# A change to a kernel

A Trainium2 kernel in raw Bass. Each change is traced through the code before it is run; then its result is given, and at the end why.

## The inputs

From the reference program:

~~~python
D_MODEL = 2048
BATCH = 1
SEQ = 256
DEPTH = 2
CHUNK = 64
EXPAND = 2
D_INNER = EXPAND * D_MODEL
HEAD_DIM = 128
N_HEADS = D_INNER // HEAD_DIM
N_LEFT_CHUNKS = 8
BAND = (N_LEFT_CHUNKS + 1) * CHUNK
REL_CLIP = 256
N_REL = 2 * REL_CLIP + 1
Q_BLOCK = 128
N_A_LAYERS = DEPTH // 2
N_B_LAYERS = DEPTH - N_A_LAYERS
EPS = 1e-6
NEG_INF = -1e30
N_META = 16
D_MIX = D_MODEL
CONV_W = D_MIX // 4
CONV_K = 31
HEAD_DIM_2 = 64
N_HEADS_2 = (D_MIX // 2) // HEAD_DIM_2
N_KV = 4
GROUP = N_HEADS_2 // N_KV
ATT_W = N_HEADS_2 * HEAD_DIM_2
KV_W = N_KV * HEAD_DIM_2
WINDOW = 128
BLOCK = 128
ROT_DIM = HEAD_DIM_2 // 4
ROPE_THETA = 500000.0
LRU_W = D_MIX // 4
LRU_HEADS = 8
LRU_HEAD_DIM = LRU_W // LRU_HEADS
LRU_CONV_K = 4
LRU_C = 8.0
IN_WIDTHS = (CONV_W, CONV_W, CONV_W,
             ATT_W, KV_W, KV_W, ATT_W,
             LRU_W, LRU_W)
IN_TOTAL = sum(IN_WIDTHS)
OUT_IN = CONV_W + ATT_W + LRU_W
LN_EPS = 1e-5
DEEPNORM_ALPHA = (2.0 * DEPTH) ** 0.25
NEG_INF_2 = -1e30
def setup_inputs(seed=0):
    out = dict(first_inputs(seed))
    for name, value in second_inputs(seed + 1).items():
        if name != "x":
            out[name + "_2"] = value
    return out
def setup_inputs(seed=0):
    import zlib
    import numpy as np
    out = dict(_drawn_inputs(seed))
    spreads = {}
    factors = {'a_norm': 8.0,
     'a_rel_bias': 8.0,
     'kv_norm': 8.0,
     'f_w': 2.912,
     'b_norm': 8.0,
     'final_norm': 2.888,
     'ln_in_g_2': 2.863,
     'conv_dw_b_2': 8.0,
     'conv_ln_g_2': 52.633,
     'conv_ln_b_2': 52.553,
     'conv_pw_b_2': 38.531,
     'attn_sinks_2': 48.367,
     'lru_conv_b_2': 8.0,
     'lru_ba_2': 200.0,
     'lru_bx_2': 64.0,
     'ln_in_b_2': 4.008}
    for name, (base, spread) in spreads.items():
        noise = np.random.default_rng([zlib.crc32(name.encode()), seed]).standard_normal(out[name].shape)
        drawn = base * np.exp(spread * noise) if base else spread * noise
        out[name] = __import__('jax').numpy.asarray(drawn.astype(out[name].dtype))
    for name, factor in factors.items():
        out[name] = (out[name] * factor).astype(out[name].dtype)
    return out
~~~

## The kernel

This version passes the check below. Parts that the changes do not touch are left out, as marked.

~~~python
from contextlib import ExitStack
import concourse.bass as bass
from concourse import mybir
import numpy as np
F32 = mybir.dt.float32
F32R = mybir.dt.float32r
ALU = mybir.AluOpType
ACT = mybir.ActivationFunctionType
AX_X = mybir.AxisListType.X
P = 128
D = 2048
KT = D // P
S = 256
META = 16
T = S + META
INNER = 4096
HEADS = INNER // P
PAIRS = HEADS // 2
UNIT_N = 256
PIECES = 4
PK = KT // PIECES
QKVG = 4
OUT_N = D // UNIT_N
EPS = 1e-6
LN_EPS = 1e-5
NEG = -1e30
SCALE = float(P) ** -0.5
CHUNK = 64
REL = 513
UNITS_ATT = QKVG * PAIRS
UNITS_OUT = 2 * OUT_N
UNIT0 = {"A": 0, "B": UNITS_ATT + UNITS_OUT}
OUTPUT0 = {"A": 0, "B": UNITS_ATT + OUT_N}
DEPTH = 2
HD = 64
HEADS_2 = 16
PAIRS_2 = HEADS_2 // 2
KV_HEADS = 4
ROT = 16
TAPS = 31
TAPS_PADDED = 33
CT = 4
COL = {"val": 0, "glu": 512, "c_gate": 1024, "q": 1536, "k": 2560, "v": 2816, "a_gate": 3072, "r_x": 4096,
# ... lines 44 to 46 left out
LAYER_VECTORS = ["ln_post_g", "ln_post_b", "conv_dw_b", "conv_ln_g", "conv_ln_b", "conv_pw_b", "lru_conv_b", "lru_ba",
                 "lru_bx", "lru_lambda", "lru_conv_w"]
VEC = {"ln_post_g": 0, "ln_post_b": 16, "conv_dw_b": 32, "conv_ln_g": 36, "conv_ln_b": 40, "conv_pw_b": 44,
       "lru_conv_b": 48, "lru_ba": 52, "lru_bx": 56, "lru_lambda": 60, "lru_conv_w": 64}
VEC_ROWS = 80
CONV_ROWS = TAPS * CT
CONV_D = CT * P
ALPHA = (2.0 * DEPTH) ** 0.25
LRU_C = 8.0
# ... lines 56 to 101 left out
    def __init__(self, tensor):
        self.tensor, self.at = tensor, 0
    def take(self, *shape):
        n = int(np.prod(shape))
        flat = self.tensor[:, self.at:self.at + n]
        self.at += n
        assert self.at <= self.tensor.shape[1], self.at
        if len(shape) == 1:
            return flat
        names = "abc"[:len(shape)]
        sizes = {x: s for x, s in zip(names, shape)}
        return flat.rearrange(f"p ({' '.join(names)}) -> p {' '.join(names)}", **sizes)
class Steps:
    def __init__(self, engine, sem):
        self.engine, self.sem, self.base, self.done = engine, sem, 0, 0
    def start(self, base):
        self.base, self.done = base, 0
    def __call__(self, instruction):
        instruction.then_inc(self.sem, 1)
        self.done += 1
        self.engine.wait_ge(self.sem, self.base + self.done)
VECTORS = ["a_norm", "b_norm", "kv_norm", "final_norm", "ln_in_g_2", "ln_in_b_2"]
def build_program(nc, io, const_at):
    with ExitStack() as ctx:
        def sb(name, shape, dt=F32):
            return ctx.enter_context(nc.sbuf_tensor(name, shape, dt))
        def sem(name):
            return ctx.enter_context(nc.semaphore(name))
# ... lines 130 to 138 left out
        proj = ctx.enter_context(nc.psum_tensor("proj", [P, 4, 512], F32))
        ps_s = ctx.enter_context(nc.psum_tensor("ps_s", [P, 2, 512], F32))
        ps_t = ctx.enter_context(nc.psum_tensor("ps_t", [P, 2, 512], F32))
        cum_dram = nc.dram_tensor("cumulative_log_forget", (HEADS, S), F32).ap()
        ident, ones = consts[:, 0:P], consts[:, P:2 * P]
        x1 = x_res[:, :, META:T]
        h_kv = operand[:, 0:KT * 512].rearrange("p (k n) -> p k n", n=512)
        h_q = operand[:, KT * 512:2 * KT * 512].rearrange("p (k n) -> p k n", n=512)
        gated = operand[:, 0:2 * KT * 512].rearrange("p (k n) -> p k n", n=512)
        one = Region(scratch)
        og = one.take(HEADS, S)
# ... lines 150 to 160 left out
        rstd, rstd_column = norm_rstd[:, 0:S], norm_rstd[:, S:S + 2]
# ... lines 162 to 168 left out
        before = p_t.rearrange("p a b -> p (a b)")
        vec_rows = before[:, 0:P]
        gate, gate_t, gate_u = (before[:, P + 2 * HEADS * n:P + 2 * HEADS * (n + 1)]
                                .rearrange("p (t h) -> p t h", t=2) for n in range(3))
# ... lines 173 to 176 left out
        fw_hi = sb("fw_hi", [P, KT, HEADS], F32R)
        fw_lo = sb("fw_lo", [P, KT, HEADS], F32R)
# ... lines 179 to 238 left out
        x_turned = sem("x_turned")
        x_copied = sem("x_copied")
# ... lines 241 to 251 left out
        h_split = sem("h_split")
# ... lines 253 to 278 left out
        og_done = sem("og_done")
        og_hi = sem("og_hi")
        og_split = sem("og_split")
# ... lines 282 to 360 left out
        phases = ("A", "B")
        def gain(vector, k):
            column = VECTORS.index(vector) * KT + k
            return gains[:, column:column + 1]
        pair0 = {"A": 0, "B": PAIRS}
# ... lines 366 to 368 left out
            def load_unit(unit, w, row0, column):
                for s in range(PIECES):
                    sp.wait_ge(pieces_split, unit * PIECES + s + 1)
                    rows = w[row0 + s * PK * P:row0 + (s + 1) * PK * P, :]
                    src = rows.rearrange("(k p) n -> p k n", p=P)[:, :, bass.ds(column, UNIT_N)]
                    sp.dma_start(w_raw[:, s], src).then_inc(raw_landed[s], 16)
# ... lines 375 to 430 left out
            def load_rows(unit, w, row0, column):
                for s in range(PIECES):
                    sp.wait_ge(pieces_split, unit * PIECES + s + 1)
                    rows = w[bass.ds(row0 + s * PK * P, PK * P), :]
                    src = rows.rearrange("(k p) n -> p k n", p=P)[:, :, bass.ds(column, UNIT_N)]
                    sp.dma_start(w_raw[:, s], src).then_inc(raw_landed[s], 16)
# ... lines 437 to 507 left out
            def affine_half(n, g, b):
                for c in range(4):
                    pool.wait_ge(ln_scaled, 4 * n + c + 1)
                    rows = slice(4 * c + 2, 4 * c + 4)
                    over_rows = [a[:, rows].unsqueeze(2).to_broadcast([P, 2, T]) for a in (g, b)]
                    pool.tensor_tensor(x_res[:, rows, :], x_res[:, rows, :], over_rows[0], ALU.mult).then_inc(affine_scaled, 1)
                    pool.wait_ge(affine_scaled, 4 * n + c + 1)
                    pool.tensor_tensor(x_res[:, rows, :], x_res[:, rows, :], over_rows[1], ALU.add).then_inc(affine_pool, 1)
# ... lines 516 to 539 left out
                def tap_of(column):
                    return vec[:, column:column + CT].unsqueeze(2).to_broadcast([P, CT, T])
# ... lines 542 to 554 left out
        def _(act):
            act.sem_inc(s_added, 1)
            act.sem_inc(o_2_taken, 1)
            def split_hi(unit, s):
                piece = unit * PIECES + s
                act.wait_ge(raw_landed[s], 16 * unit + 16)
                act.wait_ge(pieces_used, piece + 1)
                act.activation(w_hi[:, s], w_raw[:, s], ACT.Copy).then_inc(hi_ready, 1)
            def copy_half(last_unit, output, bank):
                act.wait_ge(pieces_used, PIECES * (last_unit + 2))
                act.wait_ge(proj_free, output + 2)
                act.activation(part, proj[:, 2 * bank:2 * bank + 2, S:512], ACT.Copy).then_inc(half_copied, 1)
            def root_of(n):
                act.wait_ge(mean_ready, n + 1)
                act.activation(norm_root, norm_mean, ACT.Sqrt).then_inc(root_ready, 1)
            def h_his(vector, dst, pairs):
                for pair_of_tiles in pairs:
                    for k in (2 * pair_of_tiles, 2 * pair_of_tiles + 1):
                        m = act.activation(dst[:, k, 0:S], x1[:, k, :], ACT.Identity, scale=gain(vector, k))
                    m.then_inc(h_hi, 1)
            act.wait_ge(consts_in, 16 * (5 + len(VECTORS) + 3))
            act.activation(fw_hi[:], fw, ACT.Copy).then_inc(fw_hi_ready, 1)
            for s in range(PIECES):
                split_hi(0, s)
            for j in range(KT // 2):
                act.wait_ge(x_copied, j + 1)
                if j == 0:
                    act.wait_ge(vec_copied, 1)
                h_his("a_norm", h_q, (j,))
                if j >= 1:
                    act.wait_ge(sumsq_ready, j)
                act.activation(squares, x1[:, 2 * j:2 * j + 2, :], ACT.Square).then_inc(squared, 1)
            def pair(phase, i, last):
                n = pair0[phase] + i
                unit = UNIT0[phase] + QKVG * i
                output = OUTPUT0[phase] + QKVG * i
                for s in range(PIECES):
                    split_hi(unit + 2, s)
                copy_half(unit + 1, output + 1, 1)
                for s in range(PIECES):
                    split_hi(unit + 3, s)
                copy_half(unit + 2, output + 2, 0)
                split_hi(unit + 4, 0)
                split_hi(unit + 4, 1)
                act.wait_ge(negmax_ready, n + 1)
                for h in range(2):
                    for t, (a, b) in enumerate(((0, P), (P, 384))):
                        act.activation(scores[:, h, a:b], scores[:, h, a:b], ACT.Exp, bias=row_max[:, t, h:h + 1],
                                       accum_out=row_sum[:, t, h:h + 1]).then_inc(exp_done, 1)
                split_hi(unit + 4, 2)
                split_hi(unit + 4, 3)
                copy_half(unit + 3, output + 3, 1)
                act.wait_ge(turned, n + 1)
                act.activation(p_t, ps_t[:, :, 0:384], ACT.Copy).then_inc(pt_ready, 1)
                act.wait_ge(scaled, QKVG * n + 4)
                act.activation(tanh_g, g_t, ACT.Tanh).then_inc(tanh_done, 1)
                if not last:
                    for s in range(PIECES):
                        split_hi(unit + 5, s)
                    copy_half(unit + 4, output + 4, 0)
            def gated_hi(og0, c):
                act.wait_ge(og_done, og0 + 2 * c + 3)
                act.activation(gated[:, 4 * c:4 * c + 4, 0:S], og[:, 4 * c:4 * c + 4, :], ACT.Copy).then_inc(og_hi, 1)
            for phase in phases:
                r = phases.index(phase)
                if phase == "B":
                    h_his("b_norm", h_q, range(0, 4))
                root_of(r)
                if phase == "B":
                    h_his("b_norm", h_q, range(4, 8))
                    act.wait_ge(gate_exp_in, 1)
                    act.activation(gate_t, gate_u, ACT.Exp, scale=-1.0).then_inc(gate_exp, 1)
                for s in range(PIECES):
                    split_hi(UNIT0[phase] + 1, s)
                copy_half(UNIT0[phase], OUTPUT0[phase], 0)
                with act.Fori(0, PAIRS - 1) as i:
                    pair(phase, i, False)
                pair(phase, PAIRS - 1, True)
                unit = UNIT0[phase] + UNITS_ATT
                og0 = pair0[phase]
                gated_hi(og0, 0)
                for c in range(8):
                    if c < 7:
                        gated_hi(og0, c + 1)
                    split_hi(unit + 1 + c // 4, c % 4)
                def out_update(phase, j, bank):
                    unit = UNIT0[phase] + UNITS_ATT + 2 * j
                    output = OUTPUT0[phase] + UNITS_ATT + j
                    copy_half(unit + 1, output, bank)
                    act.wait_ge(x_updated, 8 * phases.index(phase) + j + 1)
                    act.activation(squares, x1[:, bass.ds(2 * j, 2), :], ACT.Square).then_inc(squared, 1)
                out_update(phase, 0, 0)
                with act.Fori(0, (OUT_N - 2) // 2) as m:
                    for jj in range(2):
                        j = 2 * m + 1 + jj
                        u = unit + 2 * j
                        for half in range(2):
                            for s in range(PIECES):
                                split_hi(u + 1 + half, s)
                        out_update(phase, j, (1 + jj) % 2)
                j = OUT_N - 1
                u = unit + 2 * j
                for s in range(PIECES):
                    split_hi(u + 1, s)
                if phase == "A":
                    act.wait_ge(pieces_used, PIECES * (u + 2))
                for s in range(PIECES):
                    if phase == "A":
                        h_his("kv_norm", h_kv, (2 * s, 2 * s + 1) if s < 3 else (6,))
                    split_hi(u + 2, s)
                out_update(phase, j, 1)
                if phase == "A":
                    h_his("kv_norm", h_kv, (7,))
            root_of(2)
            def layer_norm(n, g, b):
                act.wait_ge(ln_summed, n + 1)
                act.activation(ln_mu, ps_t[:, 0, 0:T], ACT.Copy, scale=1.0 / D).then_inc(ln_mu_ready, 1)
                for c in range(4):
                    act.wait_ge(centred, 4 * n + c + 1)
                    if c >= 2:
                        act.wait_ge(ln_sq_used, 4 * n + c - 1)
                    act.activation(ln_sq[c % 2], x_res[:, 4 * c:4 * c + 4, :], ACT.Square).then_inc(ln_squared, 1)
                act.wait_ge(ln_mean_ready, n + 1)
                act.activation(ln_root, ln_mean, ACT.Sqrt).then_inc(ln_root_ready, 1)
                for c in range(4):
                    act.wait_ge(ln_scaled, 4 * n + c + 1)
                    for k in (4 * c, 4 * c + 1):
                        m = act.activation(x_res[:, k, :], x_res[:, k, :], ACT.Identity, scale=g[:, k:k + 1], bias=b[:, k:k + 1])
                    m.then_inc(affine_act, 1)
            g, b = (gains[:, VECTORS.index(v) * KT:(VECTORS.index(v) + 1) * KT] for v in ("ln_in_g_2", "ln_in_b_2"))
            layer_norm(0, g, b)
            def copy_output(unit, output, bank, dst, scale=1.0):
                act.wait_ge(pieces_used, PIECES * (unit + 2))
                act.wait_ge(proj_free, output + 2)
                act.activation(dst, proj[:, 2 * bank:2 * bank + 2, 0:T], ACT.Copy, scale=scale).then_inc(proj_free, 1)
            def hi_of(dst, src):
                act.activation(dst, src, ACT.Copy).then_inc(y_hi_ready, 1)
            with act.Fori(0, DEPTH) as l:
                u0 = UNIT_2 + UNITS_2 * l
                o0 = OUTPUT_2 + OUTPUTS_2 * l
                for c in range(4):
                    act.wait_ge(affine_act, 4 * l + c + 1)
                    act.wait_ge(affine_pool, 4 * l + c + 1)
                    act.activation(in_hi[:, 4 * c:4 * c + 4, :], x_res[:, 4 * c:4 * c + 4, :], ACT.Copy).then_inc(in_hi_ready, 1)
                act.wait_ge(exp_lam_in, l + 1)
                act.activation(small[:, 1, :], small[:, 0, :], ACT.Exp, scale=-1.0).then_inc(exp_lam, 1)
# ... lines 701 to 712 left out
                def exponentials(n):
                    act.wait_ge(neg_max_ready, n + 1)
                    for h in range(2):
                        act.activation(s2[:, h, 0:145], s2[:, h, 0:145], ACT.Exp, bias=neg_max[:, 0, h:h + 1],
                                       accum_out=sums_2[:, 0, h:h + 1])
                        act.activation(s2[:, h, 145:418], s2[:, h, 145:418], ACT.Exp, bias=neg_max[:, 1, h:h + 1],
                                       accum_out=sums_2[:, 1, h:h + 1])
                        m = act.activation(sm[0:META, h, :], sm[0:META, h, :], ACT.Exp, bias=neg_max[0:META, 2, h:h + 1],
                                           accum_out=sums_2[0:META, 2, h:h + 1])
                    m.then_inc(exp_2_done, 1)
                def attention_turn(kv, u, j, dst_of):
                    for e in range(2):
                        n = PAIRS_2 * l + 2 * kv + e
                        split_hi(u + e + 1, 0)
                        if e == 1:
                            act.wait_ge(o_2_done, n + 1)
                            act.activation(att[:, bass.ds(2 * kv, 1), :], ps_t[:, 0:1, 0:T], ACT.Copy).then_inc(o_2_taken, 1)
                            copy_output(u, j, 0, *dst_of(0))
                        exponentials(n)
                        for s in range(1, PIECES):
                            split_hi(u + e + 1, s)
                        act.wait_ge(turned_2, n + 1)
                        act.activation(pt2, ps_t[:, :, 0:384], ACT.Copy).then_inc(pt2_ready, 1)
                    copy_output(u + 1, j + 1, 1, *dst_of(1))
                    act.wait_ge(o_2_done, n + 2)
# ... lines 738 to 743 left out
                def gate_tanhs(count, src):
                    if count:
                        act.wait_ge(gate_used, 5 * l + count)
                    act.activation(tanh_2, src, ACT.Tanh).then_inc(gate_tanh, 1)
# ... lines 748 to 826 left out
        def _(pe):
            pe.sem_inc(pieces_used, PIECES)
            pe.sem_inc(o_2_done, 1)
            def multiply(unit, bank, rhs, first=True, last=True, chunk_wait=None):
                for s in range(PIECES):
                    pe.wait_ge(pieces_split, unit * PIECES + s + 1 + PIECES)
                    if chunk_wait is not None:
                        chunk_wait(s)
                    for kk in range(PK):
                        k = s * PK + kk
                        for t in range(2):
                            cols = slice(t * P, (t + 1) * P)
                            end = k == KT - 1
                            pe.matmul(proj[:, 2 * bank + t, :], w_hi[:, s, kk, cols], rhs[:, k, :],
                                      start=first and k == 0, stop=False)
                            m = pe.matmul(proj[:, 2 * bank + t, 0:S], w_lo[:, s, kk, cols], rhs[:, k, 0:S],
                                          start=False, stop=last and end)
                    m.then_inc(pieces_used, 1)
            def norm_sum(n, ready):
                pe.wait_ge(sumsq_ready, ready)
                pe.matmul(ps_t[:, 0, 0:S], ones, sumsq[:, 0, :], start=True, stop=False)
                pe.matmul(ps_t[:, 0, 0:S], ones, sumsq[:, 1, :], start=False, stop=True)
                for t in range(2):
                    for a in range(2):
                        m = pe.matmul(ps_t[:, 1, t:t + 1], sumsq[:, a, t * P:(t + 1) * P], ones[:, 0:1], start=a == 0, stop=a == 1)
                m.then_inc(norm_summed, 1)
# ... lines 853 to 856 left out
            for j in range(KT // 2):
                if j >= 4:
                    pe.wait_ge(x_copied, j - 3)
                for kk in range(2):
                    for t in range(2):
# ... lines 862 to 864 left out
                m.then_inc(x_turned, 1)
            def pair(phase, i, last):
                n = pair0[phase] + i
                unit = UNIT0[phase] + QKVG * i
                output = OUTPUT0[phase] + QKVG * i
                other = h_q if phase == "A" else h_kv
                pe.wait_ge(proj_free, output + 2)
                multiply(unit + 1, 1, other)
                pe.wait_ge(proj_free, output + 3)
                multiply(unit + 2, 0, other)
                pe.wait_ge(scaled, QKVG * n + 2)
                pe.wait_ge(og_done, n + 1)
                for h in range(2):
                    pe.matmul(ps_s[:, h, 0:P], q_t[:, h, 0:P], k_t[:, h, 0:P], start=True, stop=True)
                    m = pe.matmul(ps_s[:, h, P:384], q_t[:, h, P:S], k_t[:, h, :], start=True, stop=True)
                m.then_inc(scores_done, 1)
                multiply(unit + 3, 1, h_q)
                pe.wait_ge(scaled, QKVG * n + 3)
                pe.wait_ge(p_ready, n + 1)
                for h in range(2):
                    for c in range(3):
                        pe.transpose(ps_t[:, h, c * P:(c + 1) * P], scores[:, h, (0, P, 2 * P)[c]:(0, P, 2 * P)[c] + P], ident)
                    for t in range(2):
                        m = pe.transpose(ps_s[:, h, t * P:(t + 1) * P], v_t[:, h, t * P:(t + 1) * P], ident)
                m.then_inc(turned, 1)
                if not last:
                    pe.wait_ge(proj_free, output + 5)
                    multiply(unit + 4, 0, h_q)
                    values(n)
            def values(n):
                pe.wait_ge(pt_ready, n + 1)
                pe.wait_ge(v_tok_ready, n + 1)
                for h in range(2):
                    pe.matmul(ps_s[:, h, 0:S], v_tok[:, h, 0:P], p_t[:, h, 0:S], start=True, stop=False)
                    m = pe.matmul(ps_s[:, h, P:S], v_tok[:, h, P:S], p_t[:, h, S:384], start=False, stop=True)
                m.then_inc(o_done, 1)
            def gates():
                pe.wait_ge(fw_split, 1)
                for t in range(2):
                    for k in range(KT):
                        hi = h_kv[:, k, t * P:(t + 1) * P]
                        lo = h_kv[:, k, S + t * P:S + (t + 1) * P]
                        pe.matmul(ps_s[:, 0, t * HEADS:(t + 1) * HEADS], hi, fw_hi[:, k, :], start=k == 0, stop=False)
                        pe.matmul(ps_s[:, 0, t * HEADS:(t + 1) * HEADS], hi, fw_lo[:, k, :], start=False, stop=False)
                        m = pe.matmul(ps_s[:, 0, t * HEADS:(t + 1) * HEADS], lo, fw_hi[:, k, :], start=False, stop=k == KT - 1)
                m.then_inc(z_done, 1)
            def running_sums():
                pe.wait_ge(logf_ready, 1)
                pe.matmul(ps_s[:, 0, 0:HEADS], tri, gate[:, 0, :], start=True, stop=True)
                pe.matmul(ps_s[:, 0, HEADS:2 * HEADS], ones, gate[:, 0, :], start=True, stop=False)
                pe.matmul(ps_s[:, 0, HEADS:2 * HEADS], tri, gate[:, 1, :], start=False, stop=True)
                pe.matmul(ps_s[0:HEADS, 1, 0:P], gate[:, 0, :], tri, start=True, stop=True)
                pe.matmul(ps_s[0:HEADS, 1, P:S], gate[:, 0, :], ones, start=True, stop=False)
                pe.matmul(ps_s[0:HEADS, 1, P:S], gate[:, 1, :], tri, start=False, stop=True).then_inc(cum_done, 1)
            for phase in phases:
                r = phases.index(phase)
                if phase == "B":
                    pe.wait_ge(h_split, 2 * KT // 2)
                    gates()
                norm_sum(r, 8 * (r + 1))
                h0 = 0 if phase == "A" else KT
                pe.wait_ge(proj_free, OUTPUT0[phase] + 1)
                multiply(UNIT0[phase], 0, h_q, chunk_wait=lambda s: pe.wait_ge(h_split, h0 + 2 * s + 2))
                if phase == "B":
                    running_sums()
                with pe.Fori(0, PAIRS - 1) as i:
                    pair(phase, i, False)
                pair(phase, PAIRS - 1, True)
                def halves(j, bank, peeled=False):
                    unit = UNIT0[phase] + UNITS_ATT + 2 * j
                    pe.wait_ge(proj_free, OUTPUT0[phase] + UNITS_ATT + j + 1)
                    def first_wait(s):
                        if s == 1:
                            values(pair0[phase] + PAIRS - 1)
                        pe.wait_ge(og_split, 8 * r + s + 1)
                    multiply(unit, bank, gated[:, 0:KT], last=False, chunk_wait=first_wait if peeled else None)
                    wait = (lambda s: pe.wait_ge(og_split, 8 * r + 4 + s + 1)) if peeled else None
                    multiply(unit + 1, bank, gated[:, KT:2 * KT], first=False, chunk_wait=wait)
                halves(0, 0, peeled=True)
                with pe.Fori(0, (OUT_N - 2) // 2) as m:
# ... lines 945 to 952 left out
            def layer_norm_sums(n, summable):
                pe.wait_ge(ln_summable, summable)
                pe.matmul(ps_t[:, 0, 0:T], ones, ln_sums[:, 0, :], start=True, stop=False)
                pe.matmul(ps_t[:, 0, 0:T], ones, ln_sums[:, 1, :], start=False, stop=True).then_inc(ln_summed, 1)
                for c in range(4):
                    pe.wait_ge(ln_squared, 4 * n + c + 1)
                    for k in range(4):
                        m = pe.matmul(ps_t[:, 1, 0:T], ones, ln_sq[c % 2][:, k, :], start=c + k == 0, stop=c + k == 6)
                    m.then_inc(ln_sq_used, 1)
            layer_norm_sums(0, 1)
            def products(bank, t, s, kk, cols, hi, lo, first, last):
                out = proj[:, 2 * bank + t, 0:T]
                pe.matmul(out, w_hi[:, s, kk, cols], hi, start=first, stop=False)
                pe.matmul(out, w_hi[:, s, kk, cols], lo, start=False, stop=False)
                return pe.matmul(out, w_lo[:, s, kk, cols], hi, start=False, stop=last)
            def multiply_piece(unit, bank, s, hi, lo, chunk_wait=None):
                pe.wait_ge(pieces_split, unit * PIECES + s + 1 + PIECES)
                if chunk_wait is not None:
                    chunk_wait(s)
                for kk in range(PK):
                    k = s * PK + kk
                    for t in range(2):
                        m = products(bank, t, s, kk, slice(t * P, (t + 1) * P), hi[:, k, :], lo[:, k, :], k == 0, k == KT - 1)
                m.then_inc(pieces_used, 1)
            def multiply_2(unit, output, bank, hi, lo, chunk_wait=None):
                pe.wait_ge(proj_free, output + 1)
                for s in range(PIECES):
                    multiply_piece(unit, bank, s, hi, lo, chunk_wait)
            with pe.Fori(0, DEPTH) as l:
                u0 = UNIT_2 + UNITS_2 * l
# ... lines 983 to 987 left out
                for j in range(U_K):
                    wait = (lambda s: pe.wait_ge(in_split, 4 * l + s + 1)) if j == 0 else None
                    multiply_2(u0 + j, o0 + j, j % 2, in_hi, in_lo, wait)
                multiply_2(u0 + U_K, o0 + U_K, 0, in_hi, in_lo)
# ... lines 992 to 1013 left out
                def turn_probabilities(n):
                    pe.wait_ge(p_2_ready, n + 1)
                    pe.wait_ge(o_2_taken, n + 1)
                    for h in range(2):
                        pe.transpose(ps_t[:, h, 0:P], s2[:, h, META:144], ident)
                        pe.transpose(ps_t[:, h, P:2 * P], s2[:, h, 162:290], ident)
                        pe.transpose(ps_t[:, h, 2 * P:3 * P], s2[:, h, 290:418], ident)
                        pe.transpose(ps_s[0:META, h, 0:META], sm[0:META, h, 0:META], ident[0:META, 0:META])
                        pe.transpose(ps_s[0:META, h, META:144], s2[:, h, 0:META], ident)
                        m = pe.transpose(ps_s[0:META, h, 144:T], s2[:, h, 146:162], ident)
                    m.then_inc(turned_2, 1)
                def head_values(n):
                    pe.wait_ge(pt2_ready, n + 1)
                    pe.wait_ge(ptm_ready, n + 1)
                    for h in range(2):
                        out = ps_t[HD * h:HD * h + HD, 0, :]
                        pe.matmul(out[:, 0:T], v_now[0:META, 0, :], ptm[0:META, h, :], start=True, stop=False)
                        pe.matmul(out[:, META:T], v_now[:, 1, :], pt2[:, h, 0:2 * P], start=False, stop=False)
                        m = pe.matmul(out[:, META + P:T], v_now[:, 2, :], pt2[:, h, 2 * P:3 * P], start=False, stop=True)
                    m.then_inc(o_2_done, 1)
# ... lines 1034 to 1112 left out
        def _(dve):
# ... lines 1114 to 1118 left out
            def split_lo(unit, s):
                dve.wait_ge(hi_ready, unit * PIECES + s + 1)
                dve.tensor_tensor(w_lo[:, s], w_raw[:, s], w_hi[:, s].bitcast(F32), ALU.subtract).then_inc(pieces_split, 1)
            def take_output(output, bank, dst):
                dve.wait_ge(half_copied, output + 1)
                dve.tensor_tensor(dst, proj[:, 2 * bank:2 * bank + 2, 0:S], part, ALU.add).then_inc(proj_free, 1)
            def take_scaled(output, bank, dst, scale=1.0):
                take_output(output, bank, dst)
                dve.wait_ge(proj_free, output + 3)
                dve.scalar_tensor_tensor(dst, dst, scale, rstd.unsqueeze(1).to_broadcast([P, 2, S]), ALU.mult, ALU.mult)\
                   .then_inc(scaled, 1)
            def refine(rstd, mean, spare):
                step(dve.tensor_tensor(spare, mean, rstd, ALU.mult))
                step(dve.scalar_tensor_tensor(spare, spare, -0.5, rstd, ALU.mult, ALU.mult))
                return dve.scalar_tensor_tensor(rstd, spare, 1.5, rstd, ALU.add, ALU.mult)
            def mean_squares(n):
                dve.wait_ge(norm_summed, n + 1)
                dve.tensor_scalar(norm_mean[:, 0:S], ps_t[:, 0, 0:S], 1.0 / D, EPS, ALU.mult, ALU.add)
                dve.tensor_scalar(norm_mean[:, S:S + 2], ps_t[:, 1, 0:2], 1.0 / D, EPS, ALU.mult, ALU.add).then_inc(mean_ready, 1)
            def reciprocal_of_root(n):
                dve.wait_ge(root_ready, n + 1)
                step(dve.reciprocal(norm_rstd, norm_root))
                refine(norm_rstd, norm_mean, norm_spare).then_inc(rstd_ready, 1)
                dve.wait_ge(rstd_ready, n + 1)
            def h_los(first, vector, dst, pairs):
                for pair_of_tiles in pairs:
                    dve.wait_ge(h_hi, first + pair_of_tiles + 1)
                    for k in (2 * pair_of_tiles, 2 * pair_of_tiles + 1):
                        m = dve.scalar_tensor_tensor(dst[:, k, S:512], x1[:, k, :], gain(vector, k),
                                                     dst[:, k, 0:S].bitcast(F32), ALU.mult, ALU.subtract)
                    m.then_inc(h_split, 1)
            dve.memset(eps[:, 0:1], EPS).then_inc(dve_step, 1)
            dve.memset(eps[:, 1:2], LN_EPS).then_inc(dve_step, 1)
# ... lines 1152 to 1154 left out
            dve.wait_ge(fw_hi_ready, 1)
            dve.tensor_tensor(fw_lo[:], fw, fw_hi[:].bitcast(F32), ALU.subtract).then_inc(fw_split, 1)
            for s in range(PIECES):
                split_lo(0, s)
# ... lines 1159 to 1161 left out
            for j in range(KT // 2):
                dve.wait_ge(x_turned, j + 1)
                dve.tensor_copy(x1[:, 2 * j:2 * j + 2, :], proj[:, j % 4, :].rearrange("p (k s) -> p k s", k=2))\
                   .then_inc(x_copied, 1)
                if j >= 1:
                    h_los(0, "a_norm", h_q, (j - 1,))
                    dve.wait_ge(squared, j)
                    if j >= 2:
                        dve.wait_ge(sumsq_ready, j - 1)
                    dve.tensor_tensor(sumsq, sumsq, squares, ALU.add).then_inc(sumsq_ready, 1)
            h_los(0, "a_norm", h_q, (KT // 2 - 1,))
            dve.wait_ge(squared, KT // 2)
            dve.wait_ge(sumsq_ready, KT // 2 - 1)
            dve.tensor_tensor(sumsq, sumsq, squares, ALU.add).then_inc(sumsq_ready, 1)
            def pair(phase, i, last):
                n = pair0[phase] + i
                unit = UNIT0[phase] + QKVG * i
                output = OUTPUT0[phase] + QKVG * i
                for s in range(PIECES):
                    split_lo(unit + 2, s)
                take_scaled(output + 1, 1, k_t)
                for s in range(PIECES):
                    split_lo(unit + 3, s)
                take_scaled(output + 2, 0, v_t)
                dve.wait_ge(scores_done, n + 1)
                dve.wait_ge(bias_ready, n + 2)
                dve.tensor_tensor(scores, ps_s[:, :, 0:384], bias, ALU.add).then_inc(s_added, 1)
                split_lo(unit + 4, 0)
                dve.wait_ge(s_added, n + 2)
                dve.tensor_reduce(row_max[:, 0, :], scores[:, :, 0:P], AX_X, ALU.max)
                dve.tensor_reduce(row_max[:, 1, :], scores[:, :, P:384], AX_X, ALU.max).then_inc(maxed, 1)
                dve.wait_ge(maxed, n + 1)
                dve.tensor_scalar(row_max, row_max, -1.0, None, ALU.mult).then_inc(negmax_ready, 1)
                split_lo(unit + 4, 1)
                dve.wait_ge(exp_done, 4 * n + 4)
                dve.reciprocal(row_sum, row_sum).then_inc(recip_ready, 1)
                dve.wait_ge(recip_ready, n + 1)
                for h in range(2):
                    for t, (a, b) in enumerate(((0, P), (P, 384))):
                        m = dve.tensor_scalar(scores[:, h, a:b], scores[:, h, a:b], row_sum[:, t, h:h + 1], None, ALU.mult)
                m.then_inc(p_ready, 1)
                split_lo(unit + 4, 2)
                split_lo(unit + 4, 3)
                take_scaled(output + 3, 1, g_t, scale=0.5)
                dve.wait_ge(turned, n + 1)
                dve.tensor_copy(v_tok, ps_s[:, :, 0:S]).then_inc(v_tok_ready, 1)
                if not last:
                    split_lo(unit + 5, 0)
                dve.wait_ge(tanh_done, n + 1)
                dve.scalar_tensor_tensor(tanh_g, tanh_g, 1.0, g_t, ALU.add, ALU.mult).then_inc(silu_ready, 1)
                if not last:
                    for s in range(1, PIECES):
                        split_lo(unit + 5, s)
                    take_scaled(output + 4, 0, q_t, scale=SCALE)
                    gate_heads(n, 2 * i)
            def gate_heads(n, head):
                dve.wait_ge(o_done, n + 1)
                dve.wait_ge(silu_ready, n + 1)
                dve.tensor_tensor(og[:, bass.ds(head, 2), :], ps_s[:, :, 0:S], tanh_g, ALU.mult).then_inc(og_done, 1)
            def forget_gates():
                dve.wait_ge(z_done, 1)
                for t in range(2):
                    m = dve.scalar_tensor_tensor(gate[:, t, :], ps_s[:, 0, t * HEADS:(t + 1) * HEADS], rstd_column[:, t:t + 1],
                                                 fb[:, t, :], ALU.mult, ALU.add)
                step(m)
                dve.scalar_tensor_tensor(gate_u, gate, -1.0, gate, ALU.mult, ALU.max).then_inc(gate_exp_in, 1)
                step(dve.tensor_scalar(gate, gate, 0.0, None, ALU.min))
                dve.wait_ge(gate_exp, 1)
                step(dve.tensor_scalar(gate_u, gate_t, 2.0, None, ALU.add))
                step(dve.reciprocal(gate_u, gate_u))
                step(dve.tensor_tensor(gate_t, gate_t, gate_u, ALU.mult))
                step(dve.tensor_tensor(gate_u, gate_t, gate_t, ALU.mult))
                step(dve.tensor_scalar(cum, gate_u, 1.0 / 19, None, ALU.mult))
                for c in range(8, 0, -1):
                    step(dve.scalar_tensor_tensor(cum, cum, 1.0 / (2 * c + 1), gate_u, ALU.add, ALU.mult))
                step(dve.scalar_tensor_tensor(cum, cum, 1.0, gate_t, ALU.add, ALU.mult))
                dve.scalar_tensor_tensor(gate, cum, -2.0, gate, ALU.mult, ALU.add).then_inc(logf_ready, 1)
            def copy_sums():
                dve.wait_ge(cum_done, 1)
                dve.tensor_copy(cum, ps_s[:, 0, 0:2 * HEADS].rearrange("p (t h) -> p t h", t=2))
                dve.tensor_scalar(cum_row, ps_s[0:HEADS, 1, 0:S], -1.0, None, ALU.mult).then_inc(cum_copied, 1)
            for phase in phases:
                r = phases.index(phase)
# ... lines 1245 to 1256 left out
                for s in range(PIECES):
                    split_lo(UNIT0[phase] + 1, s)
                if phase == "B":
                    copy_sums()
                take_scaled(OUTPUT0[phase], 0, q_t, scale=SCALE)
                with dve.Fori(0, PAIRS - 1) as i:
                    pair(phase, i, False)
                pair(phase, PAIRS - 1, True)
                unit = UNIT0[phase] + UNITS_ATT
                def gated_lo(c):
                    dve.wait_ge(og_hi, 8 * r + c + 1)
                    chunk = slice(4 * c, 4 * c + 4)
                    dve.tensor_tensor(gated[:, chunk, S:512], og[:, chunk, :], gated[:, chunk, 0:S].bitcast(F32), ALU.subtract)\
                       .then_inc(og_split, 1)
                gated_lo(0)
                gated_lo(1)
                gate_heads(pair0[phase] + PAIRS - 1, 2 * (PAIRS - 1))
                for c in range(8):
                    if 1 <= c < 7:
                        gated_lo(c + 1)
                    split_lo(unit + 1 + c // 4, c % 4)
                def out_update(j, bank, last=False):
                    output = OUTPUT0[phase] + UNITS_ATT + j
                    take_output(output, bank, v_t)
                    dve.wait_ge(proj_free, output + 3)
                    xs = x1[:, bass.ds(2 * j, 2), :]
                    dve.tensor_tensor(xs, xs, v_t, ALU.add).then_inc(x_updated, 1)
                    if not last:
                        dve.wait_ge(squared, 8 * (r + 1) + j + 1)
                        dve.tensor_tensor(sumsq, sumsq, squares, ALU.add).then_inc(sumsq_ready, 1)
# ... lines 1287 to 1321 left out
            def over(row, n):
                return row.unsqueeze(1).to_broadcast([P, n, T])
            def layer_norm(n):
                dve.wait_ge(ln_mu_ready, n + 1)
                for c in range(4):
                    chunk = x_res[:, 4 * c:4 * c + 4, :]
                    dve.tensor_tensor(chunk, chunk, over(ln_mu, 4), ALU.subtract).then_inc(centred, 1)
                dve.wait_ge(ln_sq_used, 4 * n + 4)
                dve.tensor_scalar(ln_mean, ps_t[:, 1, 0:T], 1.0 / D, LN_EPS, ALU.mult, ALU.add).then_inc(ln_mean_ready, 1)
                dve.wait_ge(ln_root_ready, n + 1)
                step(dve.reciprocal(ln_rstd, ln_root))
                step(refine(ln_rstd, ln_mean, ln_spare))
                for c in range(4):
                    chunk = x_res[:, 4 * c:4 * c + 4, :]
                    dve.tensor_tensor(chunk, chunk, over(ln_rstd, 4), ALU.mult).then_inc(ln_scaled, 1)
            layer_norm(0)
            steps_before = step.base + step.done
            LAYER_STEPS = 32
            def half_piece_lo(unit, s):
                dve.wait_ge(hi_ready, unit * PIECES + s + 1)
                dve.tensor_tensor(w_lo[:, s, 0:2], w_raw[:, s, 0:2], w_hi[:, s, 0:2].bitcast(F32), ALU.subtract)\
                   .then_inc(pieces_split, 1)
            def lo_of(count, chunk, src):
                dve.wait_ge(y_hi_ready, 6 * l + count)
                rows = slice(4 * chunk, 4 * chunk + 4)
                return dve.tensor_tensor(y_lo[:, rows, :], src, y_hi[:, rows, :].bitcast(F32), ALU.subtract)\
                          .then_inc(y_split, 1)
            def silu_of(count, dst, half):
                dve.wait_ge(gate_tanh, 5 * l + count)
                dve.scalar_tensor_tensor(dst, tanh_2, 1.0, half, ALU.add, ALU.mult).then_inc(gate_used, 1)
                dve.wait_ge(gate_used, 5 * l + count)
# ... lines 1353 to 1413 left out
                def tap_group(count, j):
                    dve.wait_ge(conv_tap, TAPS_PADDED * l + count)
                    for t in range(CT):
                        m = dve.scalar_tensor_tensor(conv[:, t, :].unsqueeze(1), c_pad[:, t:t + 1, bass.ds(j, T)],
                                                     taps[:, bass.ds(CT * j + t, 1)], conv[:, t, :].unsqueeze(1), ALU.mult, ALU.add)
                    m.then_inc(conv_tap, 1)
# ... lines 1420 to 1517 left out
                def mixed(j, bank):
                    unit = u0 + U_OUT + j
                    output = o0 + O_OUT + j
                    dve.wait_ge(pieces_used, PIECES * (unit + 2))
                    dve.wait_ge(proj_free, output + 2)
                    xs = x_res[:, bass.ds(2 * j, 2), :]
                    dve.scalar_tensor_tensor(xs, xs, ALPHA, proj[:, 2 * bank:2 * bank + 2, 0:T], ALU.mult, ALU.add)\
                       .then_inc(proj_free, 1)
                    dve.wait_ge(proj_free, output + 3)
                    dve.wait_ge(ln_summable, OUT_N * l + j + 1)
                    dve.tensor_tensor(ln_sums, ln_sums, xs, ALU.add).then_inc(ln_summable, 1)
# ... lines 1529 to 1539 left out
NAMES = ["x", "a_norm", "a_w_in", "a_rel_bias", "a_w_out", "kv_norm", "kv_w", "f_w", "f_b", "b_norm", "b_w_in",
# ... lines 1541 to 1555 left out
def kernel(**inputs):
# ... lines 1557 to 1562 left out
    io = {name: nc.dram_tensor(f"in_{name}_dram", a.shape, mybir.dt.from_np(a.dtype), kind="ExternalInput").ap()
          for name, a in arrays.items()}
    io["out"] = nc.dram_tensor("out_dram", (1, S, D), F32, kind="ExternalOutput").ap()
# ... lines 1566 to 1569 left out
~~~

## The check

Each version is built for the chip and then run in the instruction-level simulator with its race detector on. The run must end, and the outputs must be finite and agree with the reference within bounds. A version can fail by a data race, a semaphore race, a deadlock, NaN or inf, wrong values, a read of memory that it has not written, or a refusal by the build. The simulator fills memory that was never written with NaN and refuses most reads of bytes that still belong to an earlier tile. The race detector takes semaphore waits and drains, with what follows from them, as order. Queue order serves between TensorE's matmuls and transposes, except in the row-tile case below; on another engine it does not order a compute instruction's write after an earlier compute instruction's read, whatever the distance. It also counts as data races, when nothing orders them, two engines on one PSUM bank and 32-partition quadrant, reads included; two matmuls from different row tiles of one tiling mode into one bank and quadrant; and two Pool instructions in which different Q7 cores both read or both write the same 16 partitions, the cores being counted from each operand's start partition. A wait on an engine's compute instruction covers its earlier compute instructions. Most reads of SBUF or PSUM bytes last written under another tensor's name are refused, padding included.

## Change 1, to the kernel above

~~~diff
--- before.py
+++ after.py
@@ -584,6 +584,9 @@
                 if j >= 1:
                     act.wait_ge(sumsq_ready, j)
                 act.activation(squares, x1[:, 2 * j:2 * j + 2, :], ACT.Square).then_inc(squared, 1)
+            def gated_hi(og0, c):
+                act.wait_ge(og_done, og0 + 2 * c + 3)
+                act.activation(gated[:, 4 * c:4 * c + 4, 0:S], og[:, 4 * c:4 * c + 4, :], ACT.Copy).then_inc(og_hi, 1)
             def pair(phase, i, last):
                 n = pair0[phase] + i
                 unit = UNIT0[phase] + QKVG * i
@@ -603,6 +606,9 @@
                                        accum_out=row_sum[:, t, h:h + 1]).then_inc(exp_done, 1)
                 split_hi(unit + 4, 2)
                 split_hi(unit + 4, 3)
+                if last:
+                    gated_hi(pair0[phase], 0)
+                    gated_hi(pair0[phase], 1)
                 copy_half(unit + 3, output + 3, 1)
                 act.wait_ge(turned, n + 1)
                 act.activation(p_t, ps_t[:, :, 0:384], ACT.Copy).then_inc(pt_ready, 1)
@@ -612,9 +618,6 @@
                     for s in range(PIECES):
                         split_hi(unit + 5, s)
                     copy_half(unit + 4, output + 4, 0)
-            def gated_hi(og0, c):
-                act.wait_ge(og_done, og0 + 2 * c + 3)
-                act.activation(gated[:, 4 * c:4 * c + 4, 0:S], og[:, 4 * c:4 * c + 4, :], ACT.Copy).then_inc(og_hi, 1)
             for phase in phases:
                 r = phases.index(phase)
                 if phase == "B":
@@ -632,16 +635,17 @@
                 pair(phase, PAIRS - 1, True)
                 unit = UNIT0[phase] + UNITS_ATT
                 og0 = pair0[phase]
-                gated_hi(og0, 0)
                 for c in range(8):
-                    if c < 7:
+                    if 1 <= c < 7:
                         gated_hi(og0, c + 1)
                     split_hi(unit + 1 + c // 4, c % 4)
-                def out_update(phase, j, bank):
+                def out_update(phase, j, bank, last=False):
                     unit = UNIT0[phase] + UNITS_ATT + 2 * j
                     output = OUTPUT0[phase] + UNITS_ATT + j
                     copy_half(unit + 1, output, bank)
                     act.wait_ge(x_updated, 8 * phases.index(phase) + j + 1)
+                    if last and phase == "A":
+                        h_his("kv_norm", h_kv, (7,))
                     act.activation(squares, x1[:, bass.ds(2 * j, 2), :], ACT.Square).then_inc(squared, 1)
                 out_update(phase, 0, 0)
                 with act.Fori(0, (OUT_N - 2) // 2) as m:
@@ -662,9 +666,7 @@
                     if phase == "A":
                         h_his("kv_norm", h_kv, (2 * s, 2 * s + 1) if s < 3 else (6,))
                     split_hi(u + 2, s)
-                out_update(phase, j, 1)
-                if phase == "A":
-                    h_his("kv_norm", h_kv, (7,))
+                out_update(phase, j, 1, last=True)
             root_of(2)
             def layer_norm(n, g, b):
                 act.wait_ge(ln_summed, n + 1)
@@ -900,13 +902,16 @@
                 m.then_inc(o_done, 1)
             def gates():
                 pe.wait_ge(fw_split, 1)
-                for t in range(2):
-                    for k in range(KT):
+                for k in range(KT):
+                    if k % 2 == 0:
+                        pe.wait_ge(h_split, KT // 2 + k // 2 + 1)
+                    for t in range(2):
                         hi = h_kv[:, k, t * P:(t + 1) * P]
                         lo = h_kv[:, k, S + t * P:S + (t + 1) * P]
-                        pe.matmul(ps_s[:, 0, t * HEADS:(t + 1) * HEADS], hi, fw_hi[:, k, :], start=k == 0, stop=False)
-                        pe.matmul(ps_s[:, 0, t * HEADS:(t + 1) * HEADS], hi, fw_lo[:, k, :], start=False, stop=False)
-                        m = pe.matmul(ps_s[:, 0, t * HEADS:(t + 1) * HEADS], lo, fw_hi[:, k, :], start=False, stop=k == KT - 1)
+                        out = ps_s[:, t, 0:HEADS]
+                        pe.matmul(out, hi, fw_hi[:, k, :], start=k == 0, stop=False)
+                        pe.matmul(out, hi, fw_lo[:, k, :], start=False, stop=False)
+                        m = pe.matmul(out, lo, fw_hi[:, k, :], start=False, stop=k == KT - 1)
                 m.then_inc(z_done, 1)
             def running_sums():
                 pe.wait_ge(logf_ready, 1)
@@ -919,12 +924,14 @@
             for phase in phases:
                 r = phases.index(phase)
                 if phase == "B":
-                    pe.wait_ge(h_split, 2 * KT // 2)
                     gates()
-                norm_sum(r, 8 * (r + 1))
                 h0 = 0 if phase == "A" else KT
                 pe.wait_ge(proj_free, OUTPUT0[phase] + 1)
-                multiply(UNIT0[phase], 0, h_q, chunk_wait=lambda s: pe.wait_ge(h_split, h0 + 2 * s + 2))
+                def first_wait(s):
+                    if s == (2 if phase == "A" else 1):
+                        norm_sum(r, 8 * (r + 1))
+                    pe.wait_ge(h_split, h0 + 2 * s + 2)
+                multiply(UNIT0[phase], 0, h_q, chunk_wait=first_wait)
                 if phase == "B":
                     running_sums()
                 with pe.Fori(0, PAIRS - 1) as i:
@@ -1173,6 +1180,11 @@
             dve.wait_ge(squared, KT // 2)
             dve.wait_ge(sumsq_ready, KT // 2 - 1)
             dve.tensor_tensor(sumsq, sumsq, squares, ALU.add).then_inc(sumsq_ready, 1)
+            def gated_lo(r, c):
+                dve.wait_ge(og_hi, 8 * r + c + 1)
+                chunk = slice(4 * c, 4 * c + 4)
+                dve.tensor_tensor(gated[:, chunk, S:512], og[:, chunk, :], gated[:, chunk, 0:S].bitcast(F32), ALU.subtract)\
+                   .then_inc(og_split, 1)
             def pair(phase, i, last):
                 n = pair0[phase] + i
                 unit = UNIT0[phase] + QKVG * i
@@ -1202,6 +1214,9 @@
                 m.then_inc(p_ready, 1)
                 split_lo(unit + 4, 2)
                 split_lo(unit + 4, 3)
+                if last:
+                    gated_lo(phases.index(phase), 0)
+                    gated_lo(phases.index(phase), 1)
                 take_scaled(output + 3, 1, g_t, scale=0.5)
                 dve.wait_ge(turned, n + 1)
                 dve.tensor_copy(v_tok, ps_s[:, :, 0:S]).then_inc(v_tok_ready, 1)
@@ -1221,7 +1236,7 @@
             def forget_gates():
                 dve.wait_ge(z_done, 1)
                 for t in range(2):
-                    m = dve.scalar_tensor_tensor(gate[:, t, :], ps_s[:, 0, t * HEADS:(t + 1) * HEADS], rstd_column[:, t:t + 1],
+                    m = dve.scalar_tensor_tensor(gate[:, t, :], ps_s[:, t, 0:HEADS], rstd_column[:, t:t + 1],
                                                  fb[:, t, :], ALU.mult, ALU.add)
                 step(m)
                 dve.scalar_tensor_tensor(gate_u, gate, -1.0, gate, ALU.mult, ALU.max).then_inc(gate_exp_in, 1)
@@ -1263,17 +1278,10 @@
                     pair(phase, i, False)
                 pair(phase, PAIRS - 1, True)
                 unit = UNIT0[phase] + UNITS_ATT
-                def gated_lo(c):
-                    dve.wait_ge(og_hi, 8 * r + c + 1)
-                    chunk = slice(4 * c, 4 * c + 4)
-                    dve.tensor_tensor(gated[:, chunk, S:512], og[:, chunk, :], gated[:, chunk, 0:S].bitcast(F32), ALU.subtract)\
-                       .then_inc(og_split, 1)
-                gated_lo(0)
-                gated_lo(1)
                 gate_heads(pair0[phase] + PAIRS - 1, 2 * (PAIRS - 1))
                 for c in range(8):
                     if 1 <= c < 7:
-                        gated_lo(c + 1)
+                        gated_lo(r, c + 1)
                     split_lo(unit + 1 + c // 4, c % 4)
                 def out_update(j, bank, last=False):
                     output = OUTPUT0[phase] + UNITS_ATT + j
~~~

### Trace

1. The diff, hunk by hunk.
 - ACT: `gated_hi` is defined above `pair`.
 - ACT `pair`, last trip: `gated_hi` chunks 0 and 1 come before `copy_half(unit + 3, ...)`. They touch `gated` tiles 0-7, `og`, `og_done`, `og_hi`.
 - ACT after the pairs: the leading `gated_hi(og0, 0)` goes and the loop guard becomes `1 <= c < 7`.
 - ACT `out_update`: `h_his("kv_norm", h_kv, (7,))` moves ahead of the last `squares`.
 - PE `gates`: k becomes the outer loop, with a wait on `h_split` per two tiles. The t=1 sums move to `ps_s[:, 1, 0:HEADS]`.
 - PE phase start: the wait for `h_split` 16 goes. `norm_sum` moves into the first `multiply`, at s=2 (A) or s=1 (B). This touches `proj` banks 0 and 1, `ps_t`, `sumsq_ready`.
 - DVE: `gated_lo` gains r, and chunks 0 and 1 move into the last pair. `forget_gates` reads the new `ps_s` place.

2. Early `gated_hi`: is a reader of tiles 0-7 still at work? These tiles alias `h_kv`. In the last pair of phase B, units +1 and +2 read `h_kv`, and unit +3 reads `h_q`, which is tiles 16-31. ACT has already passed `copy_half(unit + 2, ...)`, whose wait is `act.wait_ge(pieces_used, PIECES * (last_unit + 2))`. With the initial 4, that value means all four pieces of the unit are used. The `h_kv` reads have therefore finished.

3. Is `og` written by then? `gated_hi` waits for `og0 + 2 * c + 3`, so 3 and 5 for phase A. `pair` n waits for `og_done` at n + 1, so the initial value is 1 and value 5 means four pairs are gated: heads 0-7. Chunks 0 and 1 read exactly these. DVE did those `gate_heads` in earlier trips, so the wait can be met inside the last pair.

4. Chunk count: 0 and 1 in the pair, then c=1..6 gives 2..7, eight `og_hi` increments per phase. DVE's list is the same, and `gated_lo(r, c)` waits for `8 * r + c + 1`. Can the new order close a cycle? DVE reaches `gated_lo` 0 after `split_lo(unit + 4, 3)`, which needs ACT's `split_hi` placed before `gated_hi`. ACT's c=0 `split_hi(unit + 1, 0)` needs PE's first output piece, which needs only `og_split` 8r+1. PE's second piece issues `values`, whose `pt_ready` and `v_tok_ready` come from the last pair. No cycle appears.

5. `h_his` pair 7 before `squares`: `copy_half` has waited for all reads of the last output unit, and `x_updated` for the x tiles. No wait lies between the two ACT instructions, so DVE can only be delayed.

6. `gates`: could interleaved t groups clear each other's bits? On trn2, as the Trainium skill's PSUM page states, `first_mm` clears the whole 2 KiB bank over the quadrants written. `ps_s` is `[P, 2, 512]` F32, so t=0 and t=1 are different banks, and each group starts once at k=0. The increment sits on k=15, t=1, the last matmul; `forget_gates` waits for `z_done`. `running_sums` overwrites both banks only after `logf_ready`, behind DVE's reads.

7. The `gates` waits: 8 `a_norm` pairs come first, so k=0 waits for 9 and k=14 for 16. DVE raises `h_split` after waiting for ACT's high half, so both halves are present. The last old read of `ps_s`, by `gate_heads`, lies earlier on DVE than that increment.

8. The moved `norm_sum` takes the `sumsq_ready` 8 wait away from the front of phase A's first `multiply`. What did that wait cover? DVE's start loop does `dve.tensor_copy(x1[:, 2 * j:2 * j + 2, :], proj[:, j % 4, :]...)`. Trips 0-3 read banks 0-3, and trips 4-7 read banks 0-3 again. `sumsq_ready` 8 comes after all eight copies. Previously PE could not touch `proj` until they were done.

9. What remains before the first write now? PE's turning loop waits `pe.wait_ge(x_copied, j - 3)`; at j=7 this is 4, covering copies 0-3. Then come `proj_free` 1, `pieces_split` for s=0 and `h_split` 0+0+2 = 2. DVE runs copy 0; copy 1, low halves 0; copy 2, low halves 1. `h_split` 2 therefore covers copies 0-2 only.

10. Could `pieces_split` or `proj_free` cover copies 4 and 5? Unit 0's four `split_lo` calls stand before the copy loop. For `proj_free`, `take_scaled` waits for `output + 3` right after its own increment, so two counts exist before output 0, and `copy_half` for output 0 waits for 2. The initial increments are in unprinted lines. The printed copy loop raises `x_copied`, `h_split` and `sumsq_ready` only, and nothing printed ties `proj_free` to copies 4-7.

11. The collision by number: at s=0, `pe.matmul(proj[:, 2 * bank + t, :], ..., start=first and k == 0, ...)` with bank 0 writes `proj[:, 0, :]` and `proj[:, 1, :]`. Turned tiles 8 and 9 lie in bank 0 until copy 4, and tiles 10 and 11 in bank 1 until copy 5. After copy 3 DVE still has `h_los` 2, `squared` 3 and a sum before copy 4. PE needs only the turns of j=7. Queue order on PE puts the matmul behind the transposes, but not behind DVE's reads. At s=1 `h_split` 4 covers copy 4, too late for the first write to bank 0; copy 5 is covered only at s=2. The PSUM page also makes a TensorE write beside a VectorE read in one bank and quadrant a collision.

12. Phase B's move: piece 0 needs `h_split` 18, from `b_norm` low halves 0 and 1, before `norm_sum`. If DVE called `mean_squares` ahead of these there would be a cycle. That order is in left-out lines and is not judged. `ps_t`'s earlier ACT read lies far behind the `h_split` waits.

13. Weighing: the `gated`, `og`, `ps_s` and `kv_norm` moves close on their waits. The phase A matmul into `proj` banks 0 and 1 has lost its only printed order after DVE's copies 4 and 5. It occurs at the start, ahead of any phase B concern, and the unprinted initial `proj_free` is the one thing that could hide an order. A race report on `proj` is forecast; overwritten x tiles would follow from it.

Verdict before the run: it fails with a data race (chance of passing: 9 in 100).

### Result

The version failed with a data race.

~~~text
PsumBankConflict: PSUM bank conflict (core 0): DVE READ(proj) and the earlier PE WRITE(proj) both use PSUM bank 0, partitions 0-31, and nothing orders them: the earlier instruction is PE instruction #35 and engine DVE is only synchronized with PE instructions through #21.
Prior Instruction I-3560 :  PE Matmult out=[dt.float32@proj_set:[[2048, 128], [1, 256]]] in=[dt.float32r@operand_set+8192:[[17408, 128], [1, 256]], dt.float32r@w_lo_set:[[4096, 128], [1, 128]]] start_tensor_calc=False stop_tensor_calc=False tile_size=(128, 128) tile_position=(0, 0) 
Current Instruction I-9423 : DVE TensorCopy wait:S[x_turned]>=5 out=[dt.float32@x_res_set+2192:[[4352, 128], [272, 2], [1, 256]]] in=[dt.float32@proj_set:[[2048, 128], [1, 512]]]  update:S[x_copied]++1
~~~

## Trying a fix

Step 11 found this. The message's DVE TensorCopy, waiting for x_turned 5, is copy 4 from proj bank 0; PE #35 is unit 0's low-weight matmul for k=0, t=0. Waiting for x_copied 6 before that multiply restores copies 4 and 5, while norm_sum stays moved.

~~~diff
--- before.py
+++ after.py
@@ -927,4 +927,6 @@
                     gates()
                 h0 = 0 if phase == "A" else KT
+                if phase == "A":
+                    pe.wait_ge(x_copied, 6)
                 pe.wait_ge(proj_free, OUTPUT0[phase] + 1)
                 def first_wait(s):
~~~

Count 6 covers copies 0 to 5, hence banks 0 and 1. Copies 6 and 7 use banks 2 and 3, first rewritten after the s=3 wait for h_split 8. None of the eight copies needs the multiply, so the wait should end. The main remaining risk is phase B: DVE's left-out order around mean_squares may hide a cycle with norm_sum at s=1, though ACT's printed order makes that unlikely. Chance of passing: 87 in 100.

The patched version passed the check.

The run confirms that `x_copied` 6 suffices in the simulator, and that no deadlock arises in phase B with `norm_sum` at s=1; the patched version was not run on a chip. The patch cures the fault. It gives up the overlap of the first `multiply` with copies 4 and 5, which the banks forbid, and keeps that with copies 6 and 7. Every move of change 1 stays.

## Why change 1 failed

Before the change, `norm_sum(r, 8 * (r + 1))` stood ahead of the first `multiply`, and its wait for `sumsq_ready` 8 put all eight DVE copies out of `proj` before that write. The deciding rule is the check's: two engines on one PSUM bank and quadrant need an order between them.

A chip could go wrong too, depending on timing (not run): the Trainium skill's PSUM page says a TensorE write beside a VectorE read in one bank and quadrant is an error with wrong data, and x tiles 8 and 9 could be overwritten uncopied.

The trace in hindsight. The forecast was right, and by the true cause. Steps 8, 9 and 11 decided it, and they hold.

Step 10 left the initial `proj_free` open in unprinted lines; the message shows that it gives no such order. Step 12 left DVE's phase B order open, also unprinted; the patched version keeps `norm_sum` at s=1 in phase B and passes, so no deadlock arises there in the simulator. It keeps the moves of steps 2 to 7 as well. Step 7's order of DVE's `kv_norm` low halves also leaned on left-out lines.

To carry over. When a helper that contains a wait is moved later on its engine, list every buffer that the wait guarded besides the helper's own operands. Here a wait on `sumsq_ready` was also what kept matmuls off `proj` banks that DVE was still copying out.
